# A change to a kernel

A Trainium2 kernel in raw Bass. Each change is traced through the code before it is run; then its result is given, and at the end why.

## The inputs

From the reference program:

~~~python
D_MODEL = 1024
BATCH = 1
SEQ = 512
DEPTH = 1
GRID_W = 64
CTX_LEN = 256
N_ADA = 6
DIFF_HEADS = 8
DIFF_DH = 64
Q_W = 2 * DIFF_HEADS * DIFF_DH
K_W = 2 * DIFF_HEADS * DIFF_DH
V_W = DIFF_HEADS * 2 * DIFF_DH
ATTN_OUT = V_W
Q_BLK = 128
ROPE_BASE = 10000.0
SGU_CHUNK = 128
SGU_GROUPS = 8
SGU_W = 1024
SGU_GROUP_W = SGU_W // SGU_GROUPS
Z_W = 2 * SGU_W
GATE_W = 2 * D_MODEL
IN_W = Q_W + K_W + V_W + Z_W + GATE_W
PEER_HEADS = 8
PEER_N_KEYS = 128
PEER_N_EXPERTS = PEER_N_KEYS * PEER_N_KEYS
PEER_TOPK = 16
PEER_PK_DIM = 128
PEER_Q_DIM = 2 * PEER_PK_DIM
PEER_BLK = 128
RMS_EPS = 1e-6
DEPTH_2 = 2
N_MIXERS = 2
RWKV_HEAD = 64
RWKV_HEADS = D_MODEL // RWKV_HEAD
DECAY_LORA = 64
AAA_LORA = 64
MV_LORA = 32
GATE_LORA = 160
GN_EPS = 64e-5
N_RWKV_BRANCHES = 6
ATT_HEADS = 16
QK_HEAD = 64
V_HEAD = 64
Q_LORA = 256
KV_LORA = 128
IDX_HEADS = 8
IDX_DIM = 64
TOPK_MAX = 256
Q_BLOCK = 128
DSA_IN = Q_LORA + KV_LORA + IDX_DIM + IDX_HEADS
REL_BUCKETS = 32
REL_MAX_DIST = 128
def setup_inputs(seed=0):
    out = dict(first_inputs(seed))
    for name, value in second_inputs(seed + 1).items():
        if name != "x":
            out[name + "_2"] = value
    return out
def setup_inputs(seed=0):
    import zlib
    import numpy as np
    out = dict(_drawn_inputs(seed))
    spreads = {}
    factors = {'g_pre_mix': 4.968,
     'g_post_mix': 6.045,
     'g_post_ffn': 8.0,
     'b_gate': 8.0,
     'lambda_q1': 4.087,
     'lambda_q2': 8.0,
     'lambda_k2': 3.921,
     'subln_g': 7.364,
     'sgu_ln_g': 7.849,
     'sgu_ln_b': 7.892,
     'sgu_b': 7.763,
     'rwkv_w1_2': 5.348,
     'rwkv_w2_2': 5.242,
     'rwkv_a0_2': 5.475,
     'rwkv_k_k_2': 8.0,
     'rwkv_k_a_2': 5.014,
     'rwkv_lnx_g_2': 8.0,
     'rwkv_lnx_b_2': 8.0,
     'dsa_q_norm_g_2': 8.0,
     'dsa_kv_norm_g_2': 8.0,
     'dsa_kidx_g_2': 8.0,
     'dsa_kidx_b_2': 8.0,
     'ffn_conv_b_2': 5.959}
    for name, (base, spread) in spreads.items():
        noise = np.random.default_rng([zlib.crc32(name.encode()), seed]).standard_normal(out[name].shape)
        drawn = base * np.exp(spread * noise) if base else spread * noise
        out[name] = __import__('jax').numpy.asarray(drawn.astype(out[name].dtype))
    for name, factor in factors.items():
        out[name] = (out[name] * factor).astype(out[name].dtype)
    return out
~~~

## The kernel

This version passes the check below. Parts that the changes do not touch are left out, as marked.

~~~python
from contextlib import ExitStack, contextmanager
import numpy as np
import concourse.bass as bass
from concourse import mybir
F32 = mybir.dt.float32
F32R = mybir.dt.float32r
U32 = mybir.dt.uint32
BF16 = mybir.dt.bfloat16
ALU = mybir.AluOpType
ACT = mybir.ActivationFunctionType
AX = mybir.AxisListType
P = 128
D = 1024
T = 512
CTX = 256
KD = D // P
TT = T // P
W = 512
# ... lines 19 to 35 left out
        first = min([SEM_BASE, *(sem.num for sem in also)])
        nc.all_engine_barrier(sems_to_clear=range(first, SEM_BASE + len(names)))
def gather_semaphores(nc, ctx, table, slots):
    first = GATHER_BASE[table]
    return [ctx.enter_context(nc.semaphore(f"{table}{n}_rows_loaded", num=first + n)) for n in range(slots)]
# ... lines 41 to 43 left out
    def __call__(self, ins, wait=True):
# ... lines 45 to 50 left out
def tensors(nc, ctx):
    def sb(name, shape, dt=F32):
        return ctx.enter_context(nc.sbuf_tensor(name, shape, dt, allow_name_mangling=True))
    def ps(name, shape, dt=F32):
        return ctx.enter_context(nc.psum_tensor(name, shape, dt, allow_name_mangling=True))
    return sb, ps
# ... lines 57 to 61 left out
def product3(pe, out, left, right, start, stop):
    pe.matmul(out, left[0], right[0], start=start, stop=False)
    pe.matmul(out, left[0], right[1], start=False, stop=False)
    return pe.matmul(out, left[1], right[0], start=False, stop=stop)
def keep_busy(pe, out, left, right, count):
    for _ in range(count):
        pe.matmul(out, left, right, start=True, stop=True)
def split_pair(nc, ctx, name, tokens=T):
    sb, _ = tensors(nc, ctx)
    return tuple(sb(f"{name}_{part}", [P, KD, tokens], F32R) for part in ("hi", "lo"))
def split_lo(dve, split, i, acc, hi_done, copied):
    cols = slice(i * P, (i + 1) * P)
# ... lines 74 to 76 left out
def diff_attention(nc, d, split, kept, kept_loaded, branch):
    VH = 8
    KT = LK // P
    SCALE = DH ** -0.5
# ... lines 81 to 84 left out
    with phase(nc, "small_loaded", "turned", "turn_copied",
# ... lines 86 to 92 left out
        sb, ps = tensors(nc, ctx)
# ... lines 94 to 127 left out
        with nc.Block() as block:
# ... lines 129 to 199 left out
            def _(act):
# ... lines 201 to 204 left out
                for n in range(0, len(order), 2):
                    what, i = order[n]
                    act.wait_ge(turned, n + 1)
                    act.activation(tile_of(what, i)[1], turned_out(n), ACT.Copy,
                                   scale=-SCALE if what == "q" else 1.0).then_inc(turn_copied, 1)
# ... lines 210 to 304 left out
def input_products(nc, d, kept, kept_loaded):
    RING, NB, G = 8, 16, 8
    XT, AB, LP = LK // P, 4, 4
# ... lines 308 to 311 left out
    before = [sum(tiles[:b]) for b in range(NB + 1)]
# ... lines 313 to 318 left out
    with phase(nc, "r0_loaded", "r1_loaded", "r2_loaded", "r3_loaded", "r4_loaded", "r5_loaded", "r6_loaded", "r7_loaded",
# ... lines 320 to 336 left out
        sb, ps = tensors(nc, ctx)
# ... lines 338 to 355 left out
        wh = sb("ip_wh", [P, RING, W], F32R)
# ... lines 357 to 381 left out
        ones = sb("ip_ones", [P, 2 * LP - 1])
        late = sb("ip_row", [LP, 2, W])
        acc = ps("ip_acc", [P, 8, W])
# ... lines 385 to 395 left out
        def bank(m):
# ... lines 397 to 419 left out
        def cols(b):
# ... lines 421 to 426 left out
        with nc.Block() as block:
            @block.sync
            def _(sp):
                def load(n):
                    b, k = divmod(n, KD)
                    src = w_sgu if b >= 14 else w_in
# ... lines 433 to 455 left out
                def load_rows(i):
                    src = d["ctx"][i * P:(i + 1) * P] if i < CTX // P else d["x"][i * P - CTX:i * P - CTX + P]
# ... lines 458 to 496 left out
            def _(pe):
                def product(b):
                    xh, xl = s if b >= 14 else h
# ... lines 500 to 583 left out
            def _(act):
# ... lines 585 to 593 left out
                def split_h(u, k):
                    act.activation(h[0][:, k, side(u)], xT[:, k, side(u)], ACT.Identity, bias=vec[:, k, u:u + 1],
                                   scale=gain[:, k, u:u + 1]).then_inc(h_hi, 1)
# ... lines 597 to 665 left out
            def _(dve):
# ... lines 667 to 672 left out
                def rotate(b, t):
# ... lines 674 to 677 left out
                    out, src = place(b, t), bank(bank_at[b] + t)
# ... lines 679 to 785 left out
def mix_and_query(nc, d, x, branch, keys_in, keys_loaded):
    CR, QB = 16, 4
    with phase(nc, "a0_loaded", "a1_loaded", "a2_loaded", "a3_loaded", "o0_loaded", "o1_loaded", "c0_loaded", "c1_loaded", "c2_loaded",
# ... lines 789 to 797 left out
        sb, ps = tensors(nc, ctx)
        xh, xl = x
        xr = sb("mq_x", [P, D])
        rows = sb("mq_rows", [P, 2, D])
# ... lines 802 to 811 left out
        _, _, ah, al = branch
# ... lines 813 to 823 left out
        acc = ps("mq_acc", [P, 8, W])
# ... lines 825 to 1198 left out
PH = 8
# ... lines 1200 to 1217 left out
    sb, _ = tensors(nc, ctx)
# ... lines 1219 to 1225 left out
def expert_scores(nc, d, x, ut, ut_loaded, total, picked, weight, n_loaded, keyed, first):
# ... lines 1227 to 1239 left out
    with phase(nc, "u0_loaded", "u1_loaded", "u2_loaded", "u3_loaded", "u_hi", "u_lo", "h_done", "gelu_done",
# ... lines 1241 to 1252 left out
        sb, ps = tensors(nc, ctx)
        xh, xl = x
# ... lines 1255 to 1285 left out
        sb, ps = tensors(nc, ctx)
# ... lines 1287 to 1304 left out
        with nc.Block() as block:
# ... lines 1306 to 1311 left out
                def step(at, n):
                    sp.wait_ge(u_lo, at + 1)
                    load_u(at + SLOTS, n % SLOTS)
                    store(at - LATE, n - LATE)
# ... lines 1316 to 1560 left out
            def _(dve):
# ... lines 1562 to 1622 left out
                for i in range(TT):
# ... lines 1624 to 1632 left out
                    for at, rows, cols in ((0, slice(0, 4), slice(0, TK)), (4 * TK, slice(4, TK), slice(0, 4))):
                        shape = [P, PH, rows.stop - rows.start, cols.stop]
# ... lines 1635 to 1696 left out
def expert_sums(nc, d, total, picked, weight, n_loaded, keyed, ready, next_in, next_loaded, rows_stored):
    BODY = 2 * GI
    RING = 4
    HALVES = D // W
    OB = (TT - 1) * HALVES
    with phase(nc, "e0_loaded", "e1_loaded", "v0_loaded", "v1_loaded", "v_hi", "v_lo", "gated", "act_hi", "act_lo", "key_done",
# ... lines 1703 to 1707 left out
        sb, ps = tensors(nc, ctx)
# ... lines 1709 to 1724 left out
        acc = ps("jn_acc", [P, KD, P])
# ... lines 1726 to 1730 left out
        def bank(i):
# ... lines 1732 to 1735 left out
        with nc.Block() as block:
# ... lines 1737 to 1762 left out
            def _(pe):
                def body(at, first, count):
                    for m in range(count):
# ... lines 1766 to 1768 left out
                        for n in range(OB):
                            t, half = divmod(n, HALVES)
                            tok, cols = slice(t * P, (t + 1) * P), slice(half * W, (half + 1) * W)
# ... lines 1772 to 1784 left out
                for t in range(TT - 1):
                    for m in range(BODY - RING, BODY):
# ... lines 1787 to 1790 left out
                        for half in range(HALVES):
                            tok, cols = slice(t * P, (t + 1) * P), slice(half * W, (half + 1) * W)
# ... lines 1793 to 1838 left out
            def _(pool):
                steps = Steps(pool, pool_steps)
                steps(pool.memset(mhalf[:], -0.5))
                def parts():
                    pool.wait_ge(next_loaded, 64)
                    for first, count, what in ((0, 64, 3), (64, 64, 4), (128, 64, 5), (192, 64, 5), (256, 32, 5)):
                        cols = low[:, :, first:first + count]
                        part = shifted[:, :, first:first + count] if first < 256 else low[:, :, 288:320]
                        steps(pool.tensor_tensor(part, cols, mix[:, what].unsqueeze(2).to_broadcast([P, KD, count]), ALU.mult))
                        yield
                        steps(pool.tensor_tensor(cols, cols, part, ALU.subtract))
                        yield
# ... lines 1851 to 1862 left out
            def _(dve):
# ... lines 1864 to 1888 left out
                for i in range(TT):
                    dve.wait_ge(rooted, i + 1)
                    dve.wait_ge(row_loaded[i], 16)
                    for u in range(2):
                        cols = slice(u * W, (u + 1) * W)
# ... lines 1894 to 1903 left out
        sb, _ = tensors(nc, own)
# ... lines 1905 to 1915 left out
def projected_ffn(nc, d, x, w, n, x_in, x_out, first, onward=None, onward_loaded=None, bias_stored=None):
# ... lines 1917 to 1921 left out
    RING = 4
# ... lines 1923 to 1926 left out
    with phase(nc, "p0_loaded", "p1_loaded", "p2_loaded", "p3_loaded", "p_hi", "p_lo", "rows_loaded", "vec_loaded", "tile_done",
# ... lines 1928 to 1937 left out
        sb, ps = tensors(nc, ctx)
        xh, xl = x
# ... lines 1940 to 1951 left out
        wh = sb("pf_wh", [P, 2, 2, D], F32R)
# ... lines 1953 to 1976 left out
        acc = ps("pf_acc", [P, 2 * TT, W])
# ... lines 1978 to 1980 left out
        w_loaded = (w0_loaded, w1_loaded)
        def slot(b):
# ... lines 1983 to 1995 left out
        def cols(s):
            return slice(s * W, (s + 1) * W)
        with nc.Block() as block:
# ... lines 1999 to 2151 left out
            def _(act):
# ... lines 2153 to 2169 left out
                with act.Fori(0, C // 2) as i:
                    for u in range(2):
                        act.wait_ge(h_done, i * 2 + u + 1)
                        for s in range(2):
                            act.wait_ge(up_done, i * 4 + 2 * u + s + 1)
                            ch = bass.ds(i * 2 + (u + s * C), 1)
                            act.activation(cv[:, u, s, :], up[:, u, s, :], ACT.Identity, bias=cb[:, ch],
                                           scale=cw[:, ch, 2]).then_inc(base_done, 1)
# ... lines 2178 to 2196 left out
                if onward:
# ... lines 2198 to 2202 left out
                    act.activation(fb[:, W:BIAS], acc[0:AH, 3, 0:BIAS - W], ACT.Copy, scale=-1.0).then_inc(bias_copied, 1)
# ... lines 2204 to 2213 left out
            def _(pool):
                steps = Steps(pool, pool_steps)
                def split(b, u):
                    pool.wait_ge(w_hi, b + 1)
                    pool.tensor_tensor(wl[:, u], raw[:, u], wh[:, u].bitcast(F32), ALU.subtract).then_inc(w_lo, 1)
# ... lines 2219 to 2229 left out
                for b in range(2, DB):
                    pool.wait_ge(w_hi, C + b + 1)
                    hi, lo = slot(b)
                    pool.tensor_tensor(lo, raw[:, b % 2], hi.bitcast(F32), ALU.subtract).then_inc(w_lo, 1)
# ... lines 2234 to 2241 left out
            def _(dve):
                step = Steps(dve, dve_steps)
                def average(j, i, done, averaged):
                    dve.wait_ge(done, i + 1)
                    step(dve.scalar_tensor_tensor(halves(xr[:, i]), halves(xr[:, i]), ALPHA, sums(i), ALU.mult, ALU.add))
                    for s in range(2):
                        step(dve.bn_stats(st[:, j, i, s, :], xr[:, i, cols(s)]), wait=False)
# ... lines 2249 to 2255 left out
                def copy_lo(i):
                    dve.wait_ge(hi_done, i + 1)
                    dve.tensor_tensor(xl[:, :, tok(i)], turn(i), xh[:, :, tok(i)].bitcast(F32), ALU.subtract).then_inc(lo_done, 1)
                for k in range(SPLIT, KD):
                    dve.wait_ge(p_hi, k - SPLIT + 1)
                    dve.tensor_tensor(pl[:, k], ring[:, k % RING], ph[:, k].bitcast(F32), ALU.subtract).then_inc(p_lo, 1)
# ... lines 2262 to 2278 left out
                with dve.Fori(0, C // 2) as i:
                    for u in range(2):
# ... lines 2281 to 2294 left out
                        dve.tensor_tensor(hl[:, chunk, :].rearrange("p o t -> p (o t)"), h[:, u],
                                          hh[:, chunk, :].bitcast(F32).rearrange("p o t -> p (o t)"),
                                          ALU.subtract).then_inc(h_lo, 1)
# ... lines 2298 to 2301 left out
                if onward:
                    dve.wait_ge(win_loaded, 32)
                    for i in range(TT):
# ... lines 2305 to 2317 left out
                        step(dve.tensor_scalar(ki, ki, mv3[:, i, 0:1], rt3[:, i, 2:3], ALU.subtract, ALU.mult))
# ... lines 2319 to 2323 left out
RC = 64
NC_ = T // RC
LOG_DECAY = -float(np.exp(-0.5))
# ... lines 2327 to 2343 stand in the diff
            sb("ri_shim_given", [P, 32])
# ... lines 2345 to 2366 stand in the diff
        xin = (xw[:, 2], xw[:, 1], work[:, 8:16])
        xl = (xlow[:, 2], xlow[:, 1], xlow[:, 0])
        xhi = (xh[:, 0], xh[:, 2], xh[:, 1])
        r, k_, dec, a = (work[:, n, :] for n in range(4))
        v = work[:, 4:6]
        arbk = work[:, 6:10]
        kk, kn, first, c, cp, rc, nrm = (work[:, n, :] for n in range(10, 17))
        sq, b = t1, t2
# ... lines 2375 to 2382 stand in the diff
                return odd[:, what]
            return even[:, what] if what < 2 else even_v[:]
        def raw(u, what):
            return side(raw_parts, u, what)
        def wl(u, what):
            return side(low_parts, u, what)
        def copies(n, what):
            return n * len(ORDER) + AT[what] + 1
        def splits(n, what):
            return n * len(SPLIT) + NTH[what] + 1
        def parts(n, count):
            return 1 + 5 * n + count
        with nc.Block() as block:
            @block.sync
            def _(sp):
                def load(n):
                    u, at = n % 2, slice(n * P, (n + 1) * P)
# ... lines 2400 to 2409 stand in the diff
                    sp.wait_ge(parts_done, parts(n, 4))
                    sp.dma_start(d["arbk"][n], arbk).then_inc(done, 16)
                def store(n):
# ... lines 2413 to 2415 left out
                    sp.dma_start(rows(d["vg"][0], n), v[:, u]).then_inc(stored[u], 16)
                    sp.dma_start(rows(d["vg"][1], n), gate[:, u]).then_inc(stored[u], 16)
                load(0)
# ... lines 2419 to 2426 stand in the diff
                load(1)
                for n in range(KD - 2):
                    sp.wait_ge(bank_done, copies(n, 5))
# ... lines 2430 to 2439 stand in the diff
                    sp.dma_start(ar[:, u], src[:, u, 0:2, :]).then_inc(slot_loaded[u], 16)
                    sp.dma_start(bk[:, u], src[:, u, 2:4, :]).then_inc(slot_loaded[u], 16)
                    sp.dma_start(vT[:, u], d["vg"][0].rearrange("(q p) t -> p q t", p=P)[:, u, :]).then_inc(slot_loaded[u], 16)
                store_arbk(KD - 2, arbk_stored)
                store(KD - 2)
                store_arbk(KD - 1, stored[1])
                sp.wait_ge(copied, copies(KD - 1, 2))
                sp.dma_start(rows(d["vg"][0], KD - 1), v[:, 1]).then_inc(stored[1], 16)
            @block.tensor
            def _(pe):
                pe.wait_ge(low_loaded, 64)
                for s, (cols, out) in enumerate(zip(LOW, (two[:, 0, :], acc[0:64, 5, :], two[:, 1, :]))):
                    for k in range(KD):
                        if s != 1 and k == KD - 1:
                            pe.matmul(out[:, 1:T], shifted[:, k, cols], x[:, k, 0:T - 1], start=False, stop=False)
                        mm = pe.matmul(out, low[:, k, cols], x[:, k, :], start=(k == 0), stop=(k == KD - 1))
# ... lines 2456 to 2465 stand in the diff
                for n in range(KD):
                    u = n % 2
                    pe.wait_ge(w_loaded[u], 16 * LOADS * (n // 2 + 1))
                    for j, what in enumerate(ORDER):
# ... lines 2470 to 2476 stand in the diff
                            for k in range(KD):
                                if n == 0:
                                    pe.wait_ge(x_hi, NTH[what] * KD + k + 1)
# ... lines 2480 to 2486 stand in the diff
                                    pe.matmul(two[:, 0, :], ones[:], sq[:], start=True, stop=True).then_inc(summed, 1)
# ... lines 2488 to 2498 stand in the diff
                sum_rk(KD - 1)
            @block.scalar
            def _(act):
                low_funcs = (ACT.Tanh, ACT.Copy, ACT.Sigmoid, ACT.Sigmoid)
# ... lines 2503 to 2513 stand in the diff
                        act.activation(xhi[what][:, k], xin[what][:, k], ACT.Copy).then_inc(x_hi, 1)
                    split_w(0, what)
# ... lines 2516 to 2526 stand in the diff
                    for j, what in enumerate(ORDER):
                        act.wait_ge(bank_done, copies(n, what))
                        if what == 4 and n:
                            act.wait_ge(unit_steps, 2 * n)
                        if what == 2 and n >= 2:
                            act.wait_ge(stored[u], 16 * STORES * (n // 2))
                        if what == 0 and n:
                            act.wait_ge(parts_done, parts(n - 1, 4))
                        if what in (3, 4):
                            out = dec if what == 3 else a
                            ins = act.activation(out, acc[:, j, :], ACT.Sigmoid, bias=w0[:, what - 3, n:n + 1])
# ... lines 2538 to 2543 stand in the diff
                            ins = act.activation(dest, acc[:, j, :], ACT.Copy)
                            if what == 1:
                                if n == 0:
                                    act.wait_ge(x_lo, 3 * KD)
                                ins = act.activation(kk, acc[:, j, :], ACT.Copy, scale=cols[:, 0, n:n + 1])
                        ins.then_inc(copied, 1)
                        if what == 1:
                            act.wait_ge(copied, copies(n, 1))
                            if n:
                                act.wait_ge(rk_summed, n)
                            act.activation(sq[:], kk, ACT.Square).then_inc(squared, 1)
# ... lines 2555 to 2560 stand in the diff
                            act.activation(nrm, two[:, 0, :], ACT.Sqrt).then_inc(rooted, 1)
# ... lines 2562 to 2567 stand in the diff
                dve.tensor_scalar(dx[:, :, 0:1], x[:, :, 0:1], -1.0, None, ALU.mult).then_inc(mix_steps, 1)
                def difference(k):
                    dve.tensor_tensor(dx[:, k, 1:T], x[:, k, 0:T - 1], x[:, k, 1:T], ALU.subtract).then_inc(mix_steps, 1)
                def mixture(what, k):
                    dve.scalar_tensor_tensor(xin[what][:, k], dx[:, k], mix[:, what, k:k + 1], x[:, k], ALU.mult,
                                             ALU.add).then_inc(mixed, 1)
                def lower_w(n, what):
# ... lines 2575 to 2580 stand in the diff
                        dve.wait_ge(rows_stored, 16 * TT)
                    for k in range(KD):
                        if s == 0 and k + 1 < KD:
                            difference(k + 1)
                        if s == 0:
                            dve.wait_ge(mix_steps, k + 2)
                        mixture(what, k)
                    if s == len(SPLIT) - 1:
                        lower_w(0, what)
                        dve.wait_ge(low_done, 4)
                    for k in range(KD):
                        dve.wait_ge(x_hi, s * KD + k + 1)
                        dve.tensor_tensor(xl[what][:, k], xin[what][:, k], xhi[what][:, k].bitcast(F32),
# ... lines 2594 to 2605 stand in the diff
                dve.wait_ge(parts_done, 1)
                def bonus_of(n):
                    u = n % 2
                    if n >= 2:
                        dve.wait_ge(stored[u], 16 * STORES * (n // 2))
                    dve.wait_ge(copied, copies(n, 5))
                    dve.wait_ge(rk_summed, n + 1)
                    dve.tensor_tensor(bonus[:, u], two[:, 1, :], v[:, u], ALU.mult).then_inc(parts_done, 1)
                    dve.wait_ge(parts_done, 5 * n + 7 if n + 1 < KD else parts(n, 5))
                    dve.sem_inc(bonus_done, 1)
                for n in range(KD):
# ... lines 2617 to 2619 left out
                    def step(ins, wait=True):
                        nonlocal steps
                        ins.then_inc(dve_steps, 1)
                        steps += 1
                        if wait:
                            dve.wait_ge(dve_steps, base + steps)
                    def ready(what):
                        dve.wait_ge(copied, copies(n, what))
                    ready(4)
                    if n:
                        dve.wait_ge(parts_done, parts(n - 1, 4))
                    step(dve.tensor_scalar(t2[:], a, -1.0, cols[:, 1, q], ALU.add, ALU.mult), wait=False)
                    ready(3)
# ... lines 2633 to 2639 stand in the diff
                    step(dve.scalar_tensor_tensor(kn, t2[:], 1.0, k_, ALU.add, ALU.mult))
                    if n:
                        dve.wait_ge(arbk_stored, 16 * n)
                    dve.tensor_tensor(arbk[:, 3], kn, rc, ALU.mult).then_inc(parts_done, 1)
                    if n:
                        bonus_of(n - 1)
# ... lines 2646 to 2651 stand in the diff
                    dve.tensor_tensor(kk, kk, nrm, ALU.mult).then_inc(unit_steps, 1)
                    dve.wait_ge(unit_steps, n * 2 + 1)
                    dve.sem_inc(nrm_used, 1)
                    dve.scalar_tensor_tensor(arbk[:, 0], kk, -1.0, cp, ALU.mult, ALU.mult).then_inc(parts_done, 1)
                    dve.tensor_tensor(b[:], kk, a, ALU.mult).then_inc(unit_steps, 1)
                    dve.wait_ge(unit_steps, n * 2 + 2)
                    dve.tensor_tensor(arbk[:, 2], b[:], rc, ALU.mult).then_inc(parts_done, 1)
# ... lines 2659 to 2664 stand in the diff
                    assert steps == KS, steps
                bonus_of(KD - 1)
            @block.gpsimd
            def _(pool):
                def gated(n):
                    u = n % 2
                    pool.wait_ge(bonus_done, n + 1)
                    pool.tensor_tensor(bonus[:, u], bonus[:, u], norm[:, 1, n:n + 1].to_broadcast([P, T]), ALU.add).then_inc(bonus_steps, 1)
                    pool.wait_ge(bonus_steps, n * 2 + 1)
# ... lines 2674 to 2680 stand in the diff
def rwkv_chunks(nc, d, gt, hs, carried, gates, stored, slot_loaded, masks_loaded, r_all, y_all):
    LEVELS = 5
    SLOTS = 4
    with phase(nc, "slot2_loaded", "slot3_loaded", "ba_done", "ba_masked",
# ... lines 2685 to 2691 left out
        sb, ps = tensors(nc, ctx)
        bonus, gate, norm = gates
        _, ar01, bk01, vT01, mask2, lmask, emask, eye, ident, _, _ = carried
# ... lines 2695 to 2739 left out
        with nc.Block() as block:
            @block.sync
            def _(sp):
                src = d["arbk"].rearrange("q p c t -> p q c t")
                v_src = d["vg"][0].rearrange("(q p) t -> p q t", p=P)
                def load_ar(n):
                    s = n % SLOTS
                    sp.dma_start(ar(s), src[:, n, 0:2, :]).then_inc(loaded[s], 16)
                def load_bk(n):
                    s = n % SLOTS
                    sp.dma_start(bk(s), src[:, n, 2:4, :]).then_inc(loaded[s], 16)
# ... lines 2751 to 3069 left out
def rwkv_scan(nc, d, gt, hs, pc, consts, r, y, split, first):
    HQ = KD // 2
    CEN = 2
    with phase(nc, "late_loaded", "y_done", "y_added", "s_done", "s_ready", "centred", "squared", "var_done", "rooted",
# ... lines 3074 to 3076 left out
        sb, ps = tensors(nc, ctx)
        s = sb("rs_s", [P, KD, RC])
        eye, mean, cen = consts
# ... lines 3080 to 3097 left out
        raw, ph, pl, first_loaded, _ = first
# ... lines 3099 to 3234 left out
        sb, _ = tensors(nc, ctx)
# ... lines 3236 to 3250 left out
        sb, ps = tensors(nc, ctx)
        lat, kiT, wi, _, (wuq, wqi, wuk, wuv) = onward
# ... lines 3253 to 3286 left out
def sparse_attention(nc, d, o, split, bias_stored, first):
# ... lines 3288 to 3297 left out
    with phase(nc, "bias_loaded", "ident_loaded", "index_done", "relu_done", "scored", "cleared", "causal", "chosen", "masked",
# ... lines 3299 to 3303 left out
        sb, ps = tensors(nc, ctx)
# ... lines 3305 to 3315 left out
        rows = sb("sa_rows", [P, TT, D])
# ... lines 3317 to 3320 left out
        with nc.Block() as block:
# ... lines 3322 to 3458 left out
            def _(act):
# ... lines 3460 to 3465 left out
                for n in range(N + TURN):
# ... lines 3467 to 3472 left out
                    if n < N:
# ... lines 3474 to 3476 left out
                        act.activation(e[:, n % SL, 0:width(n)], lg[:, n % SL, 0:width(n)], ACT.Exp, bias=st[:, n, 0:1], scale=-1.0,
# ... lines 3478 to 3481 left out
def sparse_block(nc, d, split, onward, loaded, bias_stored, first):
    with ExitStack() as ctx:
        sb, _ = tensors(nc, ctx)
        o = {"qT": sb("so_qT", [P, KD, T]), "kT": sb("so_kT", [P, KD, T]), "v": sb("so_v", [P, TT, D]),
             "qiT": sb("so_qiT", [P, IH // 2, T]), "kiT": sb("so_kiT", [P, T]), "wi": sb("so_wi", [P, TT, IH]),
# ... lines 3487 to 3493 stand in the diff
        with ExitStack() as own:
            sb, _ = tensors(nc, own)
# ... lines 3496 to 3498 left out
            sb("ri_hold_x", [P, X_AT - KD * T - KD * 320 - 6 * KD - D])
            given = (sb("ri_x", [P, KD, T]), *small_given, shifted)
        with ExitStack() as own:
            sb, _ = tensors(nc, own)
# ... lines 3503 to 3523 left out
        sb, _ = tensors(nc, ctx)
# ... lines 3525 to 3527 left out
        first = [ctx.enter_context(nc.semaphore(f"first_{n}_loaded", num=FIRST_BASE + i)) for i, n in enumerate(("gates", "values"))]
# ... lines 3529 to 3534 left out
    with ExitStack() as own:
        sb, _ = tensors(nc, own)
        hold = sb("rc_hold", [P, CARRIED_AT - 4 * T - 2 * KD])
        gates = (sb("rc_bonus", [P, 2, T]), sb("rc_gate", [P, 2, T]), sb("rc_norm", [P, 2, KD]))
        small = [sb(name, shape) for name, shape in (
# ... lines 3540 to 3566 left out
        first = first_slices(nc, late, "fo", FIRST_SPLIT)
# ... lines 3568 to 3571 left out
        first = first_slices(nc, late, "fs", 0)
# ... lines 3573 to 3581 left out
def constants():
    f = np.float32
    c = {"ident": np.eye(P, dtype=f), "iota": np.tile(np.arange(P, dtype=f), (P, 1))}
    t = np.arange(T)
    inv = f(10000.0) ** (-np.arange(16, dtype=f) / f(16))
    ang = np.concatenate([(t // 64).astype(f)[:, None] * inv, (t % 64).astype(f)[:, None] * inv], 1)
    ang = np.repeat(ang.reshape(T, 2, 1, 16), 2, 2)
    sign = np.array([-1, 1], f)[:, None]
    c["rope"] = np.stack([np.cos(ang), np.sin(ang) * sign]).astype(f).reshape(2, TT, P, DH).transpose(2, 0, 1, 3)
    start = (np.arange(T) % RC == 0).astype(f)
    c["starts"] = np.tile(np.stack([1 - start, start])[None], (P, 1, 1)).astype(f)
    c["ones64"] = np.kron(np.eye(2, dtype=f), np.ones((64, 64), f))
    c["mean64"] = c["ones64"] / f(64)
# ... lines 3595 to 3600 stand in the diff
    c["lmask"] = np.stack([join(1, t, s), join(1, s, t)], 1)
    c["emask"] = np.stack([join(m, s, t) for m in (2, 4, 8, 16, 32)], 1)
    dist = np.maximum(T - 1 - np.arange(640), 0)
    far = 16 + (np.log(np.maximum(dist, 1).astype(f) / f(16)) / f(np.log(8.0)) * f(16)).astype(np.int32)
    c["buckets"] = (np.arange(32)[:, None] == np.where(dist < 16, dist, np.minimum(far, 31))[None]).astype(f)
    return c
def lay_out(a):
    def cols(v):
# ... lines 3609 to 3647 left out
    for n, shape in SCRATCH.items():
# ... lines 3649 to 3653 left out
~~~

## The check

Each version is built for the chip and then run in the instruction-level simulator with its race detector on. The run must end, and the outputs must be finite and agree with the reference within bounds. A version can fail by a data race, a semaphore race, a deadlock, NaN or inf, wrong values, a read of memory that it has not written, or a refusal by the build. The simulator fills memory that was never written with NaN and refuses most reads of bytes that still belong to an earlier tile.

## Change 1, to the kernel above

~~~diff
--- before.py
+++ after.py
@@ -2327,17 +2327,17 @@
 def rwkv_inputs(nc, d, given, low_loaded, rows_stored, carried, gates, stored, slot_loaded, masks_loaded):
     LOW = (slice(0, 128), slice(256, 320), slice(128, 256))
     RANKS = {3: slice(0, 64), 4: slice(64, P)}
-    ROWS = (slice(0, 64), slice(64, P), slice(0, P), slice(0, 32))
+    ROWS = (slice(0, 64), slice(64, P), slice(0, P), slice(0, P))
     ORDER = (4, 3, 1, 0, 2, 5)
     AT = {n: j for j, n in enumerate(ORDER)}
     SPLIT = (1, 0, 2)
     NTH = {what: s for s, what in enumerate(SPLIT)}
     with phase(nc, "small_loaded", "ones_loaded", "w0_loaded", "w1_loaded", "w_hi", "w_lo", "mixed", "x_hi", "x_lo", "low_done", "low_ready",
                "bank_done", "copied", "decay_step", "squared", "summed", "rooted", "nrm_used", "rk_done", "rk_summed", "out_ready",
-               "arbk_stored", "mix_steps", "dve_steps", "unit_steps", "parts_done", "bonus_done", "bonus_steps", "last_copied") as (
+               "arbk_stored", "mix_steps", "dve_steps", "unit_steps", "parts_done", "bonus_done", "bonus_steps", "last_copied", "mid_hi", "mid_lo", "small_his", "small_parts", "inverse_step") as (
             small_loaded, ones_loaded, w0_loaded, w1_loaded, w_hi, w_lo, mixed, x_hi, x_lo, low_done, low_ready,
             bank_done, copied, decay_step, squared, summed, rooted, nrm_used, rk_done, rk_summed, out_ready,
-            arbk_stored, mix_steps, dve_steps, unit_steps, parts_done, bonus_done, bonus_steps, last_copied), ExitStack() as ctx:
+            arbk_stored, mix_steps, dve_steps, unit_steps, parts_done, bonus_done, bonus_steps, last_copied, mid_hi, mid_lo, small_his, small_parts, inverse_step), ExitStack() as ctx:
         sb, ps = tensors(nc, ctx)
         x, low, mix, _, shifted = given
         def laid_out(sb, low_parts):
@@ -2345,22 +2345,29 @@
             raw1 = sb("ri_raw1", [P, 3, KD, P], low_parts)
             wh1 = sb("ri_wh1", [P, 3, KD, P], F32R)
             rows = [sb(name, shape) for name, shape in (("ri_t1", [P, T]), ("ri_t2", [P, T]), ("ri_ones", [P, P]))]
-            rows += [sb("ri_eye", [P, 32])]
-            sb("ri_shim_ones", [P, 112])
+            sb("ri_shim_ones", [P, 16])
             rows += [sb("ri_w0", [P, 2, KD]), sb("ri_cols", [P, 3, KD])]
             sb("ri_shim_cols", [P, 72])
             xh = sb("ri_xh", [P, 3, KD, T], F32R)
             xw = sb("ri_xw", [P, 3, KD, T], low_parts)
             raw0v = sb("ri_raw0v", [P, KD, P], low_parts)
-            rows += [sb(name, shape) for name, shape in (
-                ("ri_mid", [P, 3, T]), ("ri_wu", [P, 2, 3, P]), ("ri_work", [P, 17, T]))]
-            sb("ri_hold_carried", [P, 3584])
+            rows += [sb("ri_mid", [P, T]), sb("ri_mid_parts", [P, 3, T], F32R)]
+            small1 = sb("ri_small1", [P, P], low_parts), sb("ri_wu1", [P, 2, P])
+            rows += [sb("ri_work", [P, 17, T])]
+            sb("ri_hold_carried", [P, 2560])
+            small0 = sb("ri_small0", [P, P], low_parts), sb("ri_wu0", [P, 2, P])
+            small_hi0 = sb("ri_small_hi0", [P, 2, P], F32R)
+            sb("ri_hold_masks", [P, 384])
             wh0 = sb("ri_wh0", [P, 3, KD, P], F32R)
             raw0 = sb("ri_raw0", [P, 2, KD, P], low_parts)
-            return (raw0, raw0v, raw1), xw, (wh0, wh1), xh, rows
+            small_hi1 = sb("ri_small_hi1", [P, 2, P], F32R)
+            small = ((small0[0], small1[0]), (small0[1], small1[1]), (small_hi0, small_hi1))
+            return (raw0, raw0v, raw1), xw, (wh0, wh1), xh, rows, small
         with ExitStack() as own:
-            raw_parts, xw, *_ = laid_out(tensors(nc, own)[0], F32)
-        low_parts, xlow, wh, xh, (t1, t2, ones, eye, w0, cols, mid, wu, work) = laid_out(sb, F32R)
+            raw_parts, xw, _, _, _, (small_raw, _, _) = laid_out(tensors(nc, own)[0], F32)
+        low_parts, xlow, wh, xh, (t1, t2, ones, w0, cols, mid, mid_parts, work), (small_lo, wu, small_hi) = laid_out(sb, F32R)
+        low_hi, low_lo, last_parts = (mid_parts[:, n] for n in range(3))
+        eye = t2[0:64, 0:P]
         pc, ar, bk, vT, *masks = carried
         bonus, gate, norm = gates
         dx = work[:, 0:8]
@@ -2375,8 +2382,8 @@
         acc = ps("ri_acc", [P, 6, T])
         two = ps("ri_two", [P, 2, T])
         w_loaded = (w0_loaded, w1_loaded)
-        STORES, LOADS = 3, 7
-        KS = 10
+        STORES, LOADS = 3, 10
+        KS = 12
         def side(part, u, what):
             even, even_v, odd = part
             if u:
@@ -2400,10 +2407,11 @@
                     for what in SPLIT:
                         sp.dma_start(raw(u, what), d["w_rkv"][what].rearrange("(k p) n -> p k n", p=P)[:, :, at]).then_inc(
                             w_loaded[u], 16)
-                    sp.dma_start(wu[0:64, u, 0], d["w2"][:, at]).then_inc(w_loaded[u], 16)
-                    sp.dma_start(wu[64:P, u, 0], d["a2"][:, at]).then_inc(w_loaded[u], 16)
-                    sp.dma_start(wu[:, u, 1], d["g2"][0:P, at]).then_inc(w_loaded[u], 16)
-                    sp.dma_start(wu[0:32, u, 2], d["g2"][P:160, at]).then_inc(w_loaded[u], 16)
+                    sp.dma_start(small_raw[u][0:64], d["w2"][:, at]).then_inc(w_loaded[u], 16)
+                    sp.dma_start(small_raw[u][64:P], d["a2"][:, at]).then_inc(w_loaded[u], 16)
+                    sp.dma_start(wu[u][:, 0], d["g2"][0:P, at]).then_inc(w_loaded[u], 16)
+                    for i in range(4):
+                        sp.dma_start(wu[u][i * 32:i * 32 + 32, 1], d["g2"][P:160, at]).then_inc(w_loaded[u], 16)
                 def rows(name, n):
                     return name[n * P:(n + 1) * P, :]
                 def store_arbk(n, done):
@@ -2419,8 +2427,7 @@
                 sp.dma_start(norm[:], d["lnx_cols"]).then_inc(small_loaded, 16)
                 sp.wait_ge(rows_stored, 16 * TT)
                 sp.dma_start(ones[:], d["ones64"]).then_inc(ones_loaded, 16)
-                for at in (slice(0, 32), slice(32, 64)):
-                    sp.dma_start(eye[at], d["eye2"][at, at]).then_inc(ones_loaded, 16)
+                sp.dma_start(eye, d["eye32"]).then_inc(ones_loaded, 16)
                 sp.dma_start(w0[:], d["w0a0_cols"]).then_inc(small_loaded, 16)
                 sp.dma_start(cols[:], d["k_cols"]).then_inc(small_loaded, 16)
                 sp.wait_ge(low_done, 4)
@@ -2430,10 +2437,10 @@
                     load(n + 2)
                     store_arbk(n, arbk_stored)
                     store(n)
+                src = d["arbk"].rearrange("q p c t -> p q c t")
+                sp.wait_ge(bank_done, copies(KD - 2, 5))
                 for to, name in zip(masks, ("mask2", "lmask", "emask", "eye2", "ident", "mean64", "centre64")):
                     sp.dma_start(to[:], d[name]).then_inc(masks_loaded, 16)
-                src = d["arbk"].rearrange("q p c t -> p q c t")
-                sp.wait_ge(bank_done, copies(KD - 2, 5))
                 sp.wait_ge(arbk_stored, 16 * 2)
                 for u in range(2):
                     sp.wait_ge(stored[u], 16 * STORES)
@@ -2456,10 +2463,10 @@
                         if s != 1 and k < KD - 1:
                             pe.matmul(out[:, 1:T], shifted[:, k, cols], x[:, k, 0:T - 1], start=False, stop=False)
                     mm.then_inc(low_done, 1)
-                pe.wait_ge(ones_loaded, 48)
+                pe.wait_ge(ones_loaded, 32)
                 pe.wait_ge(last_copied, 3)
-                pe.matmul(acc[0:32, 5, :], eye[0:64], mid[0:64, 2, :], start=True, stop=True).then_inc(low_done, 1)
-                pe.wait_ge(low_ready, 2)
+                pe.matmul(acc[:, 5, :], eye, work[0:64, 16, :], start=True, stop=True).then_inc(low_done, 1)
+                pe.wait_ge(mid_lo, 1)
                 def sum_rk(n):
                     pe.wait_ge(rk_done, n + 1)
                     pe.matmul(two[:, 1, :], ones[:], t1[:], start=True, stop=True).then_inc(rk_summed, 1)
@@ -2470,7 +2477,8 @@
                         if n:
                             pe.wait_ge(copied, copies(n - 1, what))
                         elif what == 5:
-                            pe.wait_ge(low_ready, 4)
+                            pe.wait_ge(low_ready, 3)
+                            pe.wait_ge(mid_lo, 3)
                         if what < 3:
                             pe.wait_ge(w_hi, splits(n, what))
                             pe.wait_ge(w_lo, splits(n, what))
@@ -2480,7 +2488,7 @@
                                     pe.wait_ge(x_lo, NTH[what] * KD + k + 1)
                                 if what == 0 and k == KD // 2:
                                     if n == 0:
-                                        pe.wait_ge(ones_loaded, 48)
+                                        pe.wait_ge(ones_loaded, 32)
                                     else:
                                         pe.wait_ge(rooted, n)
                                     pe.wait_ge(squared, n + 1)
@@ -2488,11 +2496,14 @@
                                 mm = product3(pe, acc[:, j, :], (wh[u][:, what, k, :], wl(u, what)[:, k, :]),
                                               (xhi[what][:, k, :], xl[what][:, k, :]), k == 0, k == KD - 1)
                         elif what == 5:
-                            pe.matmul(acc[:, j, :], wu[:, u, 1, :], mid[:, 1, :], start=True, stop=False)
-                            mm = pe.matmul(acc[:, j, :], wu[0:32, u, 2, :], mid[0:32, 2, :], start=False, stop=True)
+                            pe.matmul(acc[:, j, :], wu[u][:, 0], mid[:], start=True, stop=False)
+                            mm = pe.matmul(acc[:, j, :], small_hi[u][:, 1], last_parts, start=False, stop=True)
                         else:
+                            if what == 4:
+                                pe.wait_ge(small_parts, 2 * n + 2)
                             rank = RANKS[what]
-                            mm = pe.matmul(acc[:, j, :], wu[rank, u, 0, :], mid[rank, 0, :], start=True, stop=True)
+                            mm = product3(pe, acc[:, j, :], (small_hi[u][rank, 0], small_lo[u][rank]),
+                                          (low_hi[rank], low_lo[rank]), True, True)
                         mm.then_inc(bank_done, 1)
                         if what == 1 and n:
                             sum_rk(n - 1)
@@ -2503,11 +2514,17 @@
                 def split_w(n, what):
                     act.wait_ge(w_loaded[n % 2], 16 * LOADS * (n // 2 + 1))
                     act.activation(wh[n % 2][:, what], raw(n % 2, what), ACT.Copy).then_inc(w_hi, 1)
+                def split_small(n):
+                    u = n % 2
+                    act.wait_ge(w_loaded[u], 16 * LOADS * (n // 2 + 1))
+                    act.activation(small_hi[u][:, 0], small_raw[u][:], ACT.Copy).then_inc(small_his, 1)
+                    act.activation(small_hi[u][:, 1], wu[u][:, 1], ACT.Copy).then_inc(small_his, 1)
                 def low_out(slot):
                     rows = ROWS[slot]
                     act.wait_ge(low_done, (1, 1, 3, 4)[slot])
                     bank = (two[:, 0, :], two[:, 0, :], two[:, 1, :], acc[:, 5, :])[slot]
-                    act.activation(mid[rows, max(slot - 1, 0), :], bank[rows], low_funcs[slot]).then_inc(low_ready, 1)
+                    out = mid[:] if slot == 2 else work[rows, 16, :]
+                    act.activation(out, bank[rows], low_funcs[slot]).then_inc(low_ready, 1)
                 for s, what in enumerate(SPLIT):
                     for k in range(KD):
                         act.wait_ge(mixed, s * KD + k + 1)
@@ -2516,11 +2533,19 @@
                     if s == 0:
                         low_out(0)
                         low_out(1)
+                        act.wait_ge(low_ready, 2)
+                        act.activation(low_hi, work[:, 16, :], ACT.Copy).then_inc(mid_hi, 1)
+                        split_small(0)
+                    elif s == 1:
+                        act.wait_ge(mid_lo, 1)
                         act.wait_ge(low_done, 2)
-                        act.activation(mid[0:32, 2, :], acc[0:32, 5, :], ACT.Copy).then_inc(last_copied, 1)
-                        act.activation(mid[32:64, 2, 1:T], acc[32:64, 5, 0:T - 1], ACT.Copy).then_inc(last_copied, 1)
+                        act.activation(work[0:32, 16, :], acc[0:32, 5, :], ACT.Copy).then_inc(last_copied, 1)
+                        act.activation(work[32:64, 16, 1:T], acc[32:64, 5, 0:T - 1], ACT.Copy).then_inc(last_copied, 1)
+                        act.activation(work[32:64, 16, 0:1], acc[32:64, 5, 0:1], ACT.Copy, scale=0.0).then_inc(last_copied, 1)
                 low_out(2)
                 low_out(3)
+                act.wait_ge(low_ready, 4)
+                act.activation(last_parts, work[:, 16, :], ACT.Copy).then_inc(mid_hi, 1)
                 act.wait_ge(small_loaded, 48)
                 for n in range(KD):
                     u = n % 2
@@ -2538,6 +2563,10 @@
                             if what == 3:
                                 ins.then_inc(decay_step, 1)
                                 act.wait_ge(decay_step, n + 1)
+                                if n:
+                                    act.wait_ge(parts_done, parts(n - 1, 3))
+                                act.activation(rc, dec, ACT.Exp, scale=-LOG_DECAY).then_inc(inverse_step, 1)
+                                act.wait_ge(inverse_step, n + 1)
                                 ins = act.activation(out, out, ACT.Exp, scale=LOG_DECAY)
                         else:
                             dest = {0: r, 1: k_, 2: v[:, u], 5: gate[:, u]}[what]
@@ -2555,6 +2584,8 @@
                             if n == 0:
                                 for to in SPLIT:
                                     split_w(1, to)
+                                split_small(1)
+                                act.wait_ge(mid_lo, 3)
                             act.wait_ge(summed, n + 1)
                             if n:
                                 act.wait_ge(nrm_used, n)
@@ -2562,6 +2593,7 @@
                             if 0 < n < KD - 1:
                                 for to in SPLIT:
                                     split_w(n + 1, to)
+                                split_small(n + 1)
             @block.vector
             def _(dve):
                 dve.wait_ge(low_loaded, 64)
@@ -2575,6 +2607,13 @@
                     u = n % 2
                     dve.wait_ge(w_hi, splits(n, what))
                     dve.tensor_tensor(wl(u, what), raw(u, what), wh[u][:, what].bitcast(F32), ALU.subtract).then_inc(w_lo, 1)
+                def lower_small(n):
+                    u = n % 2
+                    dve.wait_ge(small_his, 2 * n + 2)
+                    dve.tensor_tensor(small_lo[u][:], small_raw[u][:], small_hi[u][:, 0].bitcast(F32),
+                                      ALU.subtract).then_inc(small_parts, 1)
+                    dve.tensor_tensor(small_hi[u][64:P, 1], wu[u][64:P, 1], small_hi[u][64:P, 1].bitcast(F32),
+                                      ALU.subtract).then_inc(small_parts, 1)
                 difference(0)
                 for s, what in enumerate(SPLIT):
                     if s == 1:
@@ -2594,12 +2633,19 @@
                                           ALU.subtract).then_inc(x_lo, 1)
                     if s < len(SPLIT) - 1:
                         lower_w(0, what)
+                    if s == 0:
+                        dve.wait_ge(mid_hi, 1)
+                        dve.tensor_tensor(low_lo, work[:, 16, :], low_hi.bitcast(F32), ALU.subtract).then_inc(mid_lo, 1)
+                        lower_small(0)
+                dve.wait_ge(mid_hi, 2)
+                for at in (slice(32, 64), slice(96, P)):
+                    dve.tensor_tensor(last_parts[at], work[at, 16, :], last_parts[at].bitcast(F32), ALU.subtract).then_inc(mid_lo, 1)
                 dve.wait_ge(small_loaded, 48)
                 dve.wait_ge(mixed, 3 * KD)
                 dve.wait_ge(x_lo, 3 * KD)
                 def by_chunk(t):
                     return t.rearrange("p (e t) -> p e t", t=RC)
-                cp64, c64, dec64, first64 = by_chunk(cp), by_chunk(c), by_chunk(dec), by_chunk(first)
+                cp64, c64, dec64, rc64, first64 = by_chunk(cp), by_chunk(c), by_chunk(dec), by_chunk(rc), by_chunk(first)
                 dve.memset(first, 0.0).then_inc(mix_steps, 1)
                 dve.wait_ge(mix_steps, KD + 2)
                 dve.memset(cp, 1.0).then_inc(parts_done, 1)
@@ -2633,7 +2679,9 @@
                     step(dve.tensor_copy(first64[:, :, 0:1], dec64[:, :, 0:1]))
                     step(dve.memset(dec64[:, :, 0:1], 0.0))
                     step(dve.tensor_tensor_scan(c, dec, first, 0.0, ALU.mult, ALU.add))
-                    step(dve.reciprocal(rc, c), wait=False)
+                    step(dve.tensor_copy(first64[:, :, 0:1], rc64[:, :, 0:1]))
+                    step(dve.memset(rc64[:, :, 0:1], 0.0))
+                    step(dve.tensor_tensor_scan(rc, rc, first, 0.0, ALU.mult, ALU.add), wait=False)
                     step(dve.tensor_copy(cp64[:, :, 1:RC], c64[:, :, 0:RC - 1]), wait=False)
                     step(dve.tensor_copy(pc[:, q, :].rearrange("p o e -> p (o e)"), c64[:, :, RC - 1]))
                     ready(1)
@@ -2646,6 +2694,7 @@
                     else:
                         for what in SPLIT:
                             lower_w(1, what)
+                        lower_small(1)
                     dve.wait_ge(rooted, n + 1)
                     step(dve.tensor_scalar(nrm, nrm, 1e-12, None, ALU.max))
                     step(dve.reciprocal(nrm, nrm))
@@ -2659,6 +2708,7 @@
                     if 0 < n < KD - 1:
                         for what in SPLIT:
                             lower_w(n + 1, what)
+                        lower_small(n + 1)
                     ready(0)
                     dve.scalar_tensor_tensor(t1[:], r, cols[:, 2, q], kn, ALU.mult, ALU.mult).then_inc(rk_done, 1)
                     dve.tensor_tensor(arbk[:, 1], r, c, ALU.mult).then_inc(parts_done, 1)
@@ -2674,7 +2724,6 @@
                     pool.tensor_tensor(bonus[:, u], bonus[:, u], gate[:, u], ALU.mult).then_inc(bonus_steps, 1)
                     pool.wait_ge(bonus_steps, n * 2 + 2)
                     pool.tensor_tensor(gate[:, u], gate[:, u], norm[:, 0, n:n + 1].to_broadcast([P, T]), ALU.mult).then_inc(out_ready, 1)
-                pool.memset(mid[32:64, 2, 0:1], 0.0).then_inc(last_copied, 1)
                 pool.wait_ge(small_loaded, 48)
                 for n in range(KD - 1):
                     gated(n)
@@ -3487,7 +3536,7 @@
              "am": sb("so_am", [P, TT, T])}
         sparse_projections(nc, d, o, onward, loaded)
         sparse_attention(nc, d, o, split, bias_stored, first)
-X_AT = 19872
+X_AT = 19744
 def whole_block(nc, d):
     outer = ExitStack()
     with ExitStack() as ctx:
@@ -3595,6 +3644,7 @@
     c["centre64"] = c["ident"] - c["mean64"]
     s, t = np.arange(P)[:, None] % RC, np.arange(RC)[None]
     c["eye2"] = (s == t).astype(f)
+    c["eye32"] = np.tile(np.eye(32, dtype=f), (2, 4))
     c["mask2"] = np.stack([s < t, s <= t], 1).astype(f)
     def join(m, s, t):
         return ((s // (2 * m) == t // (2 * m)) & (s // m < t // m)).astype(f)
~~~

### Trace

1. The hunks, in order.
 - Names: `ROWS[3]` grows to all partitions. Five semaphores are added (`mid_hi`, `mid_lo`, `small_his`, `small_parts`, `inverse_step`).
 - `laid_out`: `ri_eye` goes and `ri_shim_ones` shrinks. `mid` becomes [P,T], and `mid_parts`, `small0/1`, `wu0/1` and `small_hi0/1` are added. `eye` becomes `t2[0:64, 0:P]`.
 - Counts: `LOADS` 10, `KS` 12.
 - SP: small weights are loaded to `small_raw` and `wu`, `eye32` is loaded, and the mask loads move after `bank_done`.
 - PE: new waits, the eye matmul on `work[0:64, 16]`, split products for banks 4 and 3, and `last_parts` for bank 5.
 - Act: `split_small`, the low outputs into `work[:, 16]`, and a new Exp into `rc`.
 - DVE: `lower_small`, `low_lo`, `last_parts`, and a scan in place of the reciprocal for `rc`.
 - Pool: its memset is removed. `X_AT` becomes 19744. The constant `eye32` is added.

2. Space, in fp32 words from the start of `laid_out`.
 - Up to `xh`: 32+3072+3072+512+512+128+16+16+24+72 = 7456. With `xh` 12288 this gives 19744 = `X_AT`, so `ri_x` still sits on `xw[:, 0]`.
 - Then `xw` 32032, `raw0v` 33056, `mid` 33568, `mid_parts` 35104, `small1`/`wu1` 35488, `work` 44192.
 - Then hold 46752, `small0`/`wu0` 47136, `small_hi0` 47392, hold 47776, `wh0` 50848, `raw0` 52896, `small_hi1` 53152.
 - 53152*4 = 212608 bytes. The Trainium skill's SBUF page gives about 208 KiB usable, about 212,800 bytes. It fits by about 200 bytes if the base is 0, as 19744 = `X_AT` suggests.

3. Are ten loads signalled? Three `raw`, two `small_raw`, one `wu[u][:, 0]` and four replicated copies make 10 = `LOADS`. `load(n+2)` follows `bank_done >= copies(n, 5)`, which comes after the last PE reads of `small_hi`, `small_lo` and `wu`. Slot reuse closes there.

4. Is the first use of `eye` safe in `t2`? The load follows `rows_stored`, and PE waits for `ones_loaded` 32, from two DMAs. DVE first writes `t2` after `ready(4)`. That needs bank 4, which PE computes after the eye matmul. What else lived in those bytes beforehand is decided partly in left-out allocation lines.

5. `work[:, 16]` step by step.
 - Act writes the two low halves and waits `low_ready` 2, then copies to `low_hi` (`mid_hi` 1). DVE makes `low_lo` (`mid_lo` 1).
 - Act waits `mid_lo` 1 before rewriting rows 0:32 and 32:64, with three increments to `last_copied`. Column 0 of rows 32:64 is zeroed through `scale=0.0`, which replaces the Pool memset.
 - PE waits 3, multiplies and raises `low_done` to 4. `low_out(3)` then writes all 128 rows (`low_ready` 4), Act copies to `last_parts` (`mid_hi` 2), and DVE lowers 32:64 and 96:128 (`mid_lo` 3).
 - The Sqrt into `nrm`, the same slot, follows `act.wait_ge(mid_lo, 3)`. This slot is ordered throughout.

6. Bank 5 values. `last_parts` holds hi, lo, hi, lo in blocks of 32, and `small_hi[:, 1]` holds hi, hi, lo, lo. The single K=128 matmul therefore sums all four partial products, so the arithmetic is right. PE waits `small_parts` 2n+2 at bank 4, which comes first in `ORDER`.

7. Could `small_his` and `small_parts` deadlock? At n=0 Act runs `split_small(1)` before the Sqrt, and DVE runs `lower_small(1)` before `rooted`. For n=1..6 both come after `rooted`. Neither waits on the other's later work. At s=0, DVE's `mid_hi` 1 needs `low_done` 1, `mixed` 8 and `w_loaded` 160, all raised without anything that DVE does after this wait. No cycle appears.

8. The scan for `rc`. `first` at chunk starts takes the inverse decay, `rc` starts are zeroed, and the scan multiplies onwards, which yields the inverse cumulative product. Ten steps plus copy, memset and scan minus the reciprocal give 12 = `KS`. The two writes before the scan are waited for.

9. Act's new write: `act.activation(rc, dec, ACT.Exp, scale=-LOG_DECAY)`. For n=1 it waits `parts(0, 3)` = 4: memset 1, `arbk[:, 3]` 2, `arbk[:, 0]` 3, `arbk[:, 2]` 4. That covers the earlier readers of `rc`. For n=2 it waits 9, the count at `arbk[:, 2]` of n=1 with the bonus included. Later trips close.

10. What guards the n=0 write? The guard is under `if n:`, so trip 0 skips it. The slots are `kk, kn, first, c, cp, rc, nrm = work[:, 10..16]`, so `rc` is `work[:, 15]`. `xin[2]` is `work[:, 8:16]`, so `rc` is also `xin[2][:, 7]`. At s=2, k=7, DVE reads it for `xl[2]`: `dve.tensor_tensor(xl[what][:, k], xin[what][:, k], ...)`, which brings `x_lo` to 24.

11. Does another wait order that read before Act's write? Act's waits after its own `x_hi` copies are these:
 - `low_done` 3 and 4, `low_ready` 4, and `small_loaded` 48.
 - `bank_done` 1 (bank 4) and `bank_done` 2 (bank 3), then `decay_step` 1.

 PE reaches banks 4 and 3 through `ones_loaded`, `last_copied` 3, `mid_lo` 1, `w_loaded` and `small_parts` 2. The DVE items among these, `mid_lo` 1 and `small_parts` 2, are raised at s=0. The last DVE event Act has seen is `mixed` 24, which precedes the `x_lo` loop.

12. `act.wait_ge(x_lo, 3 * KD)` exists, but it stands under `what == 1`, third in `ORDER`, just before writing `kk`. The new write happens at `what == 3`, second in `ORDER`. DVE meanwhile waits for `low_done` 4 before its s=2 subtractions, so both engines leave the same point and nothing joins them again. Act's `mid_lo` 3 wait also comes later. PE's `x_lo` waits begin only at bank 1. Scalar and Vector are separate queues, so this read and write are unordered.

13. Do `dec` and `a` share the problem? They are `work[:, 2:4]`, inside `dx`, whose last DVE reads are the mixtures covered by `mixed` 24. They are ordered, and only `rc` reaches into the live `xin[2]`.

14. Masks: they now follow `bank_done` copies(6, 5) = 42, after the last PE read of slot 0. That reuse is ordered.

15. Weighing. The unordered write to `work[:, 15]` against DVE's final `x_lo` read is missing an order on every schedule. If it landed early it would also spoil `xl[2]`, but the race is met first. The space margin is thin yet positive. The forecast is a data race in trip 0 of the scalar loop.

Verdict before the run: it fails with a data race (chance of passing: 7 in 100).

### Result

The version failed with a data race.

~~~text
RaceCondition: Single-core race (core 0)
WRITE(ri_work_15787) without proper synchronization with prior op READ(ri_work_15787) which is DVE instruction #2112, but this WRITE is only synchronized with DVE instructions through #2103.
Prior Instruction I-17295 : DVE TensorTensor wait:S[x_hi]>=24 out=[dt.float32r@ri_xw_15781_set+3584:[[12288, 128], [1, 512]]] in=[dt.float32@ri_work_15787_set+7680:[[8704, 128], [1, 512]], dt.float32@ri_xh_15780_set+7680:[[12288, 128], [1, 512]]] op=AluOpType.subtract  update:S[x_lo]++1
Current Instruction I-16922 : ACT Activation wait:S[decay_step]>=1 out=[dt.float32@ri_work_15787_set+7680:[[8704, 128], [1, 512]]] in=[dt.float32@ri_work_15787_set+1024:[[8704, 128], [1, 512]], 0, 0.6065306597126334, 0] func=ActivationFunctionType.Exp  update:S[inverse_step]++1
~~~

## Trying a fix

Steps 10 to 12 found this. The message's DVE read, offset 7680 of `ri_work` (15 * 512), is the last `x_lo` subtraction on `xin[2][:, 7]`; the Scalar write there is the new trip-0 Exp into `rc`. The guard under `if n:` needs a branch for trip 0 that waits for `x_lo` 24.

~~~diff
--- before.py
+++ after.py
@@ -2566,4 +2566,6 @@
                                 if n:
                                     act.wait_ge(parts_done, parts(n - 1, 3))
+                                else:
+                                    act.wait_ge(x_lo, 3 * KD)
                                 act.activation(rc, dec, ACT.Exp, scale=-LOG_DECAY).then_inc(inverse_step, 1)
                                 act.wait_ge(inverse_step, n + 1)
~~~

`x_lo` 24 is raised by the very subtraction that the message names, so the Exp now follows it. The subtractions need only `x_hi` and `low_done` 4, both raised without anything that Scalar does after this point, so no cycle arises. No count or space total changes. The remaining risk is a fault hidden behind this race, likely in the shifted layout or in left-out lines; the printed reuses of `rc`, `dec` and the small slots recount as ordered. Chance of passing: 83 in 100.

The patched version passed the check.

The run confirms that the race is gone and no other fault showed; the patched version was not run on a chip. The forecast's "need only `x_hi` and `low_done` 4" is too narrow: `lower_w(0, 2)`, queued before them, waits for `w_hi`, which Scalar raised earlier. The patch cures the fault: it adds the missing wait and takes back nothing else of the change. The `x_lo` wait under `what == 1` could have moved up to the same place instead; that was not run.

## Why change 1 failed

The Trainium skill's architecture overview gives the rule: engines run in parallel and order only through semaphores, and unsynchronized access to the same memory is a hazard. Before the change DVE wrote `rc` itself, with `dve.reciprocal(rc, c)`, after its own `dve.wait_ge(x_lo, 3 * KD)`. On a chip, an early Exp would corrupt `xl[2]`. That is not run, and how often the timing allows it is unknown.

The trace in hindsight. The forecast was right, by the real cause. Steps 10 to 12 decided it. Steps 10 and 12 hold. The list of Scalar's waits in step 11 leaves out `w_loaded`, on which `split_w(0, 2)` waits after the last `x_hi` copy. The loads of `load(0)` raise that count, and they do not wait for `x_lo`, so the conclusion of the step stands. The space sum (212608 bytes, about 200 under about 212,800), the ten loads, `KS` 12, the thresholds 4 and 9, and `copies(6, 5)` = 42 all recount. Step 4 rests partly on left-out lines. The patched version's pass settles for the simulator the doubts on space, values, `t2` as `eye` and deadlock.

To carry over. When a write to an aliased slot moves from one engine to another, list every earlier reader and writer of those bytes under every name and check the new engine's waits in the first trip, where an `if n:` guard is skipped.
